# A change to a kernel

A Trainium2 kernel in raw Bass. Each change is traced through the code before it is run; then its result is given, and at the end why.

## The inputs

From the reference program:

~~~python
D_MODEL = 1024
BATCH = 1
SEQ = 256
DEPTH = 2
CHUNK = 64
MEM_LEN = 256
Q_BLOCK = 128
N_MIXERS = 2
DA_HEADS = 6
DA_HEAD_DIM = 64
DA_WIDTH = DA_HEADS * 2 * DA_HEAD_DIM
HG_HEADS = 6
HG_KEY_DIM = 128
HG_VAL_DIM = 128
HG_KEY_WIDTH = HG_HEADS * HG_KEY_DIM
HG_VAL_WIDTH = HG_HEADS * HG_VAL_DIM
MEM_HEADS = 4
MEM_HEAD_DIM = 64
MEM_WIDTH = MEM_HEADS * MEM_HEAD_DIM
MIX_WIDTH = DA_WIDTH + MEM_WIDTH
D_FF_DENSE = 2816
N_EXPERTS = 8
TOP_K = 2
D_FF_EXPERT = 3584
EPS = 1e-6
MASK_VALUE = -1e30
N_A = (DEPTH + 1) // 2
N_B = DEPTH // 2
F32 = jnp.float32
RET_HEADS = 4
RET_DK = 256
RET_DV = 512
RET_CHUNK = 128
MLA_HEADS = 8
MLA_NOPE = 128
MLA_ROPE = 64
MLA_V = 128
MLA_Q_RANK = 256
MLA_KV_RANK = 256
ATTN_Q_BLOCK = 128
MOBA_HEADS = 16
MOBA_DH = D_MODEL // MOBA_HEADS
MOBA_BLOCK = 256
MOBA_TOPK = 3
MOBA_Q_CHUNK = 32
ROPE_THETA = 10000.0
LN_EPS = 1e-5
RMS_EPS = 1e-6
NEG = -1e30
DN_ALPHA = (2.0 * DEPTH) ** 0.25
DN_BETA = (8.0 * DEPTH) ** -0.25
N_ODD = DEPTH // 2
def setup_inputs(seed=0):
    out = dict(first_inputs(seed))
    for name, value in second_inputs(seed + 1).items():
        if name != "x":
            out[name + "_2"] = value
    for name, value in third_inputs(seed + 2).items():
        if name != "x":
            out[name + "_3"] = value
    return out
def setup_inputs(seed=0):
    import zlib
    import numpy as np
    out = dict(_drawn_inputs(seed))
    spreads = {}
    factors = {'a_mem_norm': 8.0,
     'b_out_norm': 3.324,
     'b_mem_norm': 8.0,
     'q_norm_even_2': 8.0,
     'kv_norm_even_2': 8.0,
     'norm_post_3': 2.958,
     'mlstm_conv_b_3': 2.692}
    for name, (base, spread) in spreads.items():
        noise = np.random.default_rng([zlib.crc32(name.encode()), seed]).standard_normal(out[name].shape)
        drawn = base * np.exp(spread * noise) if base else spread * noise
        out[name] = __import__('jax').numpy.asarray(drawn.astype(out[name].dtype))
    for name, factor in factors.items():
        out[name] = (out[name] * factor).astype(out[name].dtype)
    return out
~~~

## The kernel

This version passes the check below. Parts that the changes do not touch are left out, as marked.

~~~python
from contextlib import ExitStack, contextmanager
import numpy as np
import concourse.bass as bass
from concourse import mybir
F32 = mybir.dt.float32
F32R = mybir.dt.float32r
I32 = mybir.dt.int32
U32 = mybir.dt.uint32
ACT = mybir.ActivationFunctionType
ALU = mybir.AluOpType
AX_X = mybir.AxisListType.X
ds = bass.ds
P = 128
S = 256
TT = S // P
D = 1024
# ... lines 17 to 23 stand in the diff
def constant_arrays():
    t = np.arange(S)
    c = {}
    c["ident"] = np.eye(P)
    c["upper"] = np.triu(np.ones((P, P)))
    c["ones"] = np.ones((P, P))
    def token_major(m):
        return m.reshape(TT, P, -1).transpose(1, 0, 2)
    causal = np.where(t[None, :] <= t[:, None], 0.0, NEG)
    c["causal"] = token_major(causal)
    allowed = (t[None, :] // 64) <= (t[:, None] // 64)
    dist = np.abs(t[:, None] - t[None, :]).astype(np.float32)
    biases = [np.where(allowed, -np.float32(s) * dist, NEG) for s in alibi_slopes(6)]
    c["alibi"] = np.stack([np.concatenate([b[P:, :], b[:P, :P]], 1) for b in biases], 1)
    rel = (t[None, :] - t[:, None]).astype(np.float64)
    log_g = np.log(1.0 - 2.0 ** (-5.0 - np.arange(4)))
    c["decay"] = np.stack([token_major(np.where(rel >= 0, np.exp(g * np.maximum(rel, 0)) / 16.0, 0.0))
                           for g in log_g], 1)
    j, tt = np.arange(P)[:, None], np.arange(P)[None, :]
    sums, masks = [np.where(j > tt, 1.0, 0.0)], []
    for half in (64, 32, 16, 8, 4, 2, 1):
        mid = (tt // (2 * half)) * 2 * half + half
        sums.append(np.where(tt >= mid, (j >= mid) & (j <= tt), (j > tt) & (j < mid)))
        s_, t_ = np.arange(P)[:, None], np.arange(P)[None, :]
        masks.append((s_ // (2 * half) == t_ // (2 * half)) & (s_ % (2 * half) < half) & (t_ % (2 * half) >= half))
    sums.append(np.where(j <= tt, 1.0, 0.0))
    masks.append(np.eye(P))
    c["levels"] = np.stack(sums, 1)
    c["level_masks"] = np.stack(masks, 1)
    pair = np.zeros((P, P))
    for i in range(0, P, 2):
        pair[i, i + 1], pair[i + 1, i] = -1.0, 1.0
    half = np.zeros((P, P))
    for b in (0, 64):
        for i in range(32):
            half[b + i, b + 32 + i], half[b + 32 + i, b + i] = -1.0, 1.0
    c["pair_rot"], c["half_rot"] = pair.T, half.T
    lin = np.linspace(0.0, 1.0, P, dtype=np.float32)
    ret = (np.float32(1.0) / (np.float32(10000.0) ** lin)).astype(np.float32)
    ang = (np.float32(1.0) / np.float32(10000.0) ** (np.arange(0, 64, 2, dtype=np.float32) / np.float32(64))
           ).astype(np.float32)
    c["freq"] = np.stack([np.repeat(ret[:64], 2), np.repeat(ret[64:], 2), np.tile(ang, 4)], 1)
    n_cmp = S // 16 - 1
    end = np.arange(n_cmp) * 16 + 31
    c["cmp_mask"] = token_major(np.where(end[None, :] <= t[:, None], 0.0, NEG))
    c["experts"] = np.tile(np.arange(8.0), (P, 1))
    c["slots"] = np.tile(np.arange(float(S)), (P, 1))
    return {k: np.ascontiguousarray(v.reshape(v.shape[0], -1), dtype=np.float32) for k, v in c.items()}
def column_table():
    rows, at = [], {}
    def add(key, name, offset, n):
        at[key] = sum(r[2] for r in rows)
        rows.append((name, offset, n))
    for key, n in (("a_norm_mix", 8), ("a_mem_norm", 8), ("b_norm_mix", 8), ("b_mem_norm", 8), ("dense_norm", 8),
                   ("moe_norm", 8), ("a_subln", 1), ("b_out_norm", 1), ("q_norm_even_2", 2), ("kv_norm_even_2", 2),
                   ("norm_pre_3", 8), ("mlstm_norm_3", 8), ("conf_ln_g_3", 8), ("conf_ln_b_3", 8),
                   ("conf_dw_b_3", 8), ("mlstm_conv_b_3", 16)):
        add(key, key, 0, n)
    add("shift", "b_ada_3", 0, 8)
    add("scale", "b_ada_3", 1024, 8)
    add("gate", "b_ada_3", 2048, 8)
    for key, off, n in (("qk", 0, 16), ("ao", 3072, 8), ("az", 4096, 8), ("ba", 5128, 8), ("bb", 6152, 8),
                        ("bz", 7176, 8), ("cq", 8200, 8), ("ckc", 9224, 2), ("cvc", 9480, 2), ("cks", 9736, 2),
                        ("ckw", 10248, 2), ("cz", 10784, 8), ("mg", 11808, 24)):
        add(key, "b_in_3", off, n)
    add("conv", "mlstm_conv_w_3", 0, 64)
    add("pe", "nsa_cmp_pe_3", 0, 64)
    add("dw", "conf_dw_w_3", 0, 248)
    return rows, at
COLUMN_ROWS, COL = column_table()
N_COLS = sum(r[2] for r in COLUMN_ROWS)
class Fields:
    pass
class Order:
    def __init__(self, eng, sem):
        self.eng, self.sem, self.n = eng, sem, 0
    def __call__(self, instruction):
        instruction.then_inc(self.sem, 1)
# ... lines 102 to 111 stand in the diff
def stage(k, name):
# ... lines 113 to 123 stand in the diff
    def whole(p):
        def part(a, b):
            rows = w[(k0 + a) * P:(k0 + b) * P, :].rearrange("(k p) c -> p k c", p=P)
            cols = c0 + p * width
            return (lambda slot: slot[:, a * width:b * width].rearrange("p (k c) -> p k c", k=b - a),
                    rows[:, :, ds(cols, width)])
        return [part(0, half), part(half, nk)]
    r = Fields()
    r.source = source or (src if callable(src) else lambda p: src)
    r.kind, r.src, r.evict, r.on, r.count, r.width, r.nk = kind, src, evict, on, count, width, nk
    r.acc, r.n, r.tiles, r.rows, r.loads, r.bias = acc, n, tiles, rows, loads or whole, bias
    r.split = isinstance(src, tuple)
    r.parts = (2 if width >= 2 * P else 1) if r.split else 0
    r.per_turn = SLOTS
    w_ = width // max(r.parts, 1)
    grid = lambda slot: slot[:, 0:nk * width].rearrange("p (k c) -> p k c", k=nk)
    r.by_rows = r.split and kind == "T" and r.parts == 2
    if r.by_rows:
        r.part_view = lambda slot, p, h: grid(slot)[:, h * (nk // 2):(h + 1) * (nk // 2), :]
        r.part_shape = lambda p: (nk // 2, width)
    else:
        r.part_view = lambda slot, p, h: grid(slot)[:, :, h * w_:(h + 1) * w_]
        r.part_shape = lambda p: (nk, w_)
    r.pieces = pieces
    return r
def grouped_loads(w, nk, outer, inner, pick):
    def loads(p):
        out = []
        for kk in range(nk):
            rows = pick(w[kk * P:(kk + 1) * P, :], p)
            out.append((lambda slot, kk=kk: slot[:, kk * outer * inner:(kk + 1) * outer * inner]
                        .rearrange("p (g c) -> p g c", g=outer), rows))
        return out
    return loads
def nonzero(value):
    return not isinstance(value, int) or value > 0
class Stream:
    def __init__(self, k):
        self.k = k
        self.jobs = []
        self.starts = []
        self.flat = []
        self.groups = self.halves = self.pairs = 0
        self.at = 0
    def add(self, runs):
        self.jobs.append(runs)
        self.starts.append(len(self.flat))
        for r in runs:
            r.first, r.group, r.halves, r.pairs = len(self.flat), self.groups, self.halves, self.pairs
            self.flat += [(r, p) for p in range(r.count)]
            self.groups += r.count // r.acc if r.kind not in ("experts", "routed") else 0
            self.halves += r.count * r.parts
            self.pairs += r.count * (r.parts == 2)
    def place(self, r, i, j):
        m, per = Fields(), r.per_turn
        m.r, m.j, m.i = r, j, i
        m.p = i * per + j
        m.number = i * per + (r.first + j)
        m.slot = (r.first + j) % SLOTS
        m.uses = i * (per // SLOTS) + (r.first + j) // SLOTS
        group = r.group + j // r.acc
        m.bank, m.before = group % SLOTS, i + group // SLOTS
        m.halves = i * (per * r.parts) + (r.halves + j * r.parts)
        m.pairs = i * (per * (r.parts == 2)) + (r.pairs + j * (r.parts == 2))
        return m
    def load(self, sp, r, i, j):
        m = self.place(r, i, j)
        if nonzero(m.uses):
            sp.wait_ge(self.k.panel_used, m.number - (SLOTS - 1))
        for dst, src in (r.loads(m.p) if r.kind != "experts" else r.expert_loads(i + j // r.per_turn, j % r.per_turn)):
            sp.dma_start(dst(self.k.ring[:, m.slot, :]), src).then_inc(self.k.panel_loaded[m.slot], 16)
    def load_range(self, sp, a, b):
        while a < b:
            r, p = self.flat[a]
            n = min(r.count - p, b - a)
            trips = n // r.per_turn if n >= 2 * r.per_turn and a >= SLOTS else 0
            if trips:
                with sp.Fori(0, trips) as i:
# ... lines 202 to 366 left out
            def _(sp):
                for dst, src in extra:
                    sp.dma_start(dst, src).then_inc(extra_loaded, 16)
                self.ahead(sp)
                if extra:
                    sp.wait_ge(extra_loaded, 16 * len(extra))
            @st.block.tensor
            def _(pe):
                beside = steps.get("pe")
                if features:
                    for c in range(DC):
                        turn(c)
                for r in runs:
                    if not beside and not features:
                        self.each(pe, r, lambda m: self.products(pe, m))
                        continue
                    for p in range(r.count):
                        self.products(pe, self.place(r, 0, p), by_chunk=features and r is runs[0] and p == 0)
                        if not beside:
                            continue
                        for step in beside.get(r.first - runs[0].first + p + 2, ()):
                            step()
            @st.block.scalar
            def _(act):
                self.each_with_next(act, runs, lambda m, halves=(0, 1): self.round_weights(act, m, halves),
                                    lambda m: evict(act, m, "act"), steps.get("act", {}))
            @st.block.vector
            def _(dve):
                self.each_with_next(dve, runs, lambda m, halves=(0, 1): self.rest_of_weights(dve, m, halves),
                                    lambda m: evict(dve, m, "dve"), steps.get("dve", {}), evict_first=norm)
            if "pool" in steps:
                @st.block.gpsimd
                def _(pool):
                    for step in steps["pool"]:
                        step()
# ... lines 402 to 426 left out
    return k.cols[:, COL[key] + c:COL[key] + c + 1]
def features_of(k, st, banks, x, out, gain, shift=None):
    nc = k.nc
    turned, high_ready, split = st.sem("turned"), st.sem("high_ready"), st.sem("features_split")
    def chunk(c):
        return k.ps[:, banks[c // 2], (c % 2) * S:(c % 2 + 1) * S]
    def turn(c):
        for t in range(TT):
            last = nc.tensor.matmul(chunk(c)[:, t * P:(t + 1) * P], x[:, t, c * P:(c + 1) * P], k.diag[:, t, :],
                                    start=True, stop=True)
        last.then_inc(turned, 1)
    def high(c):
        nc.scalar.wait_ge(turned, 2 * (c // 2) + 2)
        nc.scalar.activation(out[0][:, c, :], chunk(c), ACT.Identity, scale=gain(c),
                             bias=shift(c) if shift else 0.0).then_inc(high_ready, 1)
    def low(c):
        nc.vector.wait_ge(high_ready, 2 * (c // 2) + 2)
        hi = out[0][:, c, :].bitcast(F32)
        nc.vector.scalar_tensor_tensor(out[1][:, c, :], chunk(c), gain(c), hi, ALU.mult,
                                       ALU.subtract).then_inc(split, 1)
    return turn, high, low, split
def scales_of(k, st, eps=1e-6):
    nc = k.nc
    squares_summed, half_ready, root_ready = st.sem("squares_summed"), st.sem("half_ready"), st.sem("root_ready")
    scale_ready = st.sem("scale_ready")
    def squares(half, x, junk):
        if half:
            nc.scalar.wait_ge(squares_summed, 1)
        for t in range(TT):
            last = nc.scalar.activation(junk(t), x[:, t, half * 512:(half + 1) * 512], ACT.Square,
                                        accum_out=k.stat[:, 2 * half + t:2 * half + t + 1])
        last.then_inc(squares_summed, 1)
    def first_half():
        nc.vector.wait_ge(squares_summed, 1)
        nc.vector.tensor_scalar(k.stat[:, 4:6], k.stat[:, 0:2], 1.0 / D, eps, ALU.mult, ALU.add).then_inc(half_ready, 1)
    def roots():
        nc.scalar.wait_ge(squares_summed, 2)
        nc.scalar.wait_ge(half_ready, 1)
        for t in range(TT):
            last = nc.scalar.activation(k.stat[:, 6 + t:7 + t], k.stat[:, 2 + t:3 + t], ACT.Sqrt, scale=1.0 / D,
                                        bias=k.stat[:, 4 + t:5 + t])
        last.then_inc(root_ready, 1)
    def scales():
        nc.vector.wait_ge(root_ready, 1)
        nc.vector.reciprocal(k.stat[:, 6:8], k.stat[:, 6:8]).then_inc(scale_ready, 1)
        nc.vector.wait_ge(scale_ready, 1)
        for t in range(TT):
            nc.vector.tensor_scalar(k.diag[:, t, :], k.ident[:, :], k.stat[:, 6 + t:7 + t], None, ALU.mult)
    return squares, first_half, roots, scales
def residual_scales(k, st):
    squares, first_half, roots, scales = scales_of(k, st)
    run_ = k.stream.jobs[k.stream.at][0]
    junk = lambda t: k.ps[:, 6 + t, :]
    def added(half):
        m = k.stream.place(run_, 0, half)
        k.nc.scalar.wait_ge(k.group_read[m.bank], m.before + 1)
        squares(half, k.x, junk)
    return {"act": {2: [lambda: added(0)], 3: [lambda: added(1), roots]}, "dve": {2: [first_half], 3: [scales]}}
def input_scales(k, st):
    squares, first_half, roots, scales = scales_of(k, st)
    junk = lambda t: k.ps[:, 6 + t, :]
    return {"act": {3: [lambda: squares(0, k.x, junk), lambda: squares(1, k.x, junk)], 4: [roots]},
            "dve": {3: [first_half], 4: [scales]}}
def scaled_tokens(k, st, x, gain_row):
    def scale():
        for t in range(TT):
            k.nc.vector.scalar_tensor_tensor(k.xn[:, t, :], x[:, t, :], k.stat[:, 6 + t:7 + t], gain_row, ALU.mult,
                                             ALU.mult)
    return {"dve": {1: [scale]}}
def normed_features(k, name, x, out, gain=None, shift=None, eps=1e-6, second=None, zeros=None):
    nc = k.nc
    with stage(k, name) as st:
        squares_summed, mean_ready = st.sem("squares_summed"), st.sem("mean_ready")
        root_ready, scaled = st.sem("root_ready"), st.sem("scaled")
        transposed, dve_order = st.sem("transposed"), st.sem("dve_order")
        high_ready = st.sem("high_ready")
        y = k.xn if gain is not None else x
        split = isinstance(out, tuple)
        high = out[0] if split else out
# ... lines 506 to 514 stand in the diff
                for t in range(TT):
                    squares = k.ps[:, 4 + 2 * t:6 + 2 * t, :].rearrange("p b n -> p (b n)")
                    last = nc.scalar.activation(squares, x[:, t, :], ACT.Square, accum_out=k.stat[:, t:t + 1])
                last.then_inc(squares_summed, 1)
                act.wait_ge(mean_ready, 1)
                nc.scalar.activation(k.stat[:, 4:6], k.stat[:, 2:4], ACT.Sqrt).then_inc(root_ready, 1)
            for c in range(DC):
                act.wait_ge(transposed, c // 2 + 1)
                if gain is None:
                    last = nc.scalar.activation(high[:, c, :], chunk(c), ACT.Copy)
                else:
                    last = nc.scalar.activation(high[:, c, :], chunk(c), ACT.Identity, scale=gain(c),
                                                bias=shift(c) if shift else 0.0)
                if second:
                    last = nc.scalar.activation(second[0][0][:, c, :], chunk(c), ACT.Identity, scale=second[1](c))
                if c % 2:
                    last.then_inc(high_ready, 1)
        @st.block.vector
        def _(dve):
            o = Order(dve, dve_order)
            if gain is not None:
                dve.wait_ge(squares_summed, 1)
                nc.vector.tensor_scalar(k.stat[:, 2:4], k.stat[:, 0:2], 1.0 / D, eps, ALU.mult,
                                        ALU.add).then_inc(mean_ready, 1)
                dve.wait_ge(root_ready, 1)
                o(nc.vector.reciprocal(k.stat[:, 6:8], k.stat[:, 4:6]))
                for t in range(TT):
                    nc.vector.tensor_scalar(k.xn[:, t, :], x[:, t, :], k.stat[:, 6 + t:7 + t], None,
                                            ALU.mult).then_inc(scaled, 1)
            if not split:
                return
            for c in range(DC):
                dve.wait_ge(high_ready, c // 2 + 1)
                low, hi = out[1][:, c, :], out[0][:, c, :].bitcast(F32)
                if second:
                    nc.vector.scalar_tensor_tensor(second[0][1][:, c, :], chunk(c), second[1](c),
                                                   second[0][0][:, c, :].bitcast(F32), ALU.mult, ALU.subtract)
                if gain is None:
                    nc.vector.tensor_tensor(low, chunk(c), hi, ALU.subtract)
                elif shift is None:
                    nc.vector.scalar_tensor_tensor(low, chunk(c), gain(c), hi, ALU.mult, ALU.subtract)
                else:
                    o(nc.vector.tensor_scalar(chunk(c), chunk(c), gain(c), shift(c), ALU.mult, ALU.add))
                    nc.vector.tensor_tensor(low, chunk(c), hi, ALU.subtract)
        @st.block.tensor
        def _(pe):
            if gain is not None:
                pe.wait_ge(scaled, TT)
            for c in range(DC):
                for t in range(TT):
                    last = nc.tensor.transpose(k.ps[:, c // 2, (c % 2) * S + t * P:(c % 2) * S + (t + 1) * P],
                                               y[:, t, c * P:(c + 1) * P], k.ident[:, :])
                if c % 2:
                    last.then_inc(transposed, 1)
def feature_norm(k, name, x, heads, per, out, tmp, eps, pieces, center=False, gain=None, one_gain=None, shift=None,
                 gate=None):
    nc = k.nc
    with stage(k, name) as st:
        ones_ready, sums_ready = st.sem("ones_ready"), st.sem("sums_ready")
        centred, squared, squares_ready = st.sem("centred"), st.sem("squared"), st.sem("squares_ready")
        root_ready, dve_order, scaled = st.sem("root_ready"), st.sem("dve_order"), st.sem("scaled")
        silu_ready = st.sem("silu_ready")
        by_head = lambda y: y.rearrange("p (h g) n -> p h g n", h=heads)
        n = len(pieces)
        tokens = S if pieces[0][1] == (0, S) else P
        def of(y, p):
            (h0, h1), (t0, t1) = pieces[p]
            return by_head(y)[:, h0:h1, :, t0:t1]
        def sums(first_bank, p):
            (h0, h1), _ = pieces[p]
            return k.ps[:, first_bank + p % 2, 0:(h1 - h0) * tokens]
        def spread(row, p):
            (h0, h1), _ = pieces[p]
            return row.rearrange("p (h n) -> p h n", h=h1 - h0).unsqueeze(2).broadcast_to([P, h1 - h0, per, tokens])
        def root(p):
            (h0, h1), _ = pieces[p]
            return k.norm_row[:, (p % 2) * 512:(p % 2) * 512 + (h1 - h0) * tokens]
        @st.block.tensor
        def _(pe):
            pe.wait_ge(ones_ready, 1)
            def total(y, bank, p):
                (h0, h1), (t0, t1) = pieces[p]
                for h in range(h1 - h0):
                    for g in range(per):
                        last = nc.tensor.matmul(sums(bank, p)[:, h * tokens:(h + 1) * tokens], k.ones_n[:, :],
                                                y[:, (h0 + h) * per + g, t0:t1], start=(g == 0), stop=(g == per - 1))
                return last
            for s in range(n + 1):
                if s < n and center:
                    if s >= 2:
                        pe.wait_ge(centred, s - 1)
                    total(x, 0, s).then_inc(sums_ready, 1)
                if s >= 1:
                    pe.wait_ge(squared, s)
                    if s >= 3:
                        pe.wait_ge(root_ready, s - 2)
                    total(tmp, 4, s - 1).then_inc(squares_ready, 1)
# ... lines 612 to 921 left out
        def _(sp):
            for dst, src in extra:
                sp.dma_start(dst, src).then_inc(extra_loaded, 16)
            stream.ahead(sp)
            if extra:
                sp.wait_ge(extra_loaded, 16 * len(extra))
        if beside:
            @st.block.gpsimd
            def _(pool):
                for i in range(24):
                    request(i)
# ... lines 933 to 970 left out
        def _(act):
            def expert(e):
                def panel(c):
                    if c < gu:
                        act.wait_ge(k.panel_used, e * per + (r.first + c + 1))
                        if later(e, c // 2):
                            act.wait_ge(product_ready, e * gu + (c - 1))
                        nc.scalar.activation(gated[:, c % 2, :], k.ps[:, 2 * (c % 2), :],
                                             ACT.Silu).then_inc(silu_ready, 1)
                with_next(e, lambda m, halves=(0, 1): stream.round_weights(act, m, halves), panel)
            for c in range(DC):
                high(c)
            stream.open_stage(lambda m, halves: stream.round_weights(act, m, halves))
            over_experts(act, expert)
            for half in range(2):
                act.wait_ge(x_added, half + 1)
                squares(half, x, lambda t: k.ps[:, 2 * half + t, :])
            roots()
# ... lines 989 to 1530 left out
        def _(sp):
            for dst, src in pairs:
                sp.dma_start(dst, src).then_inc(loaded, 16)
            sp.wait_ge(loaded, 16 * len(pairs))
# ... lines 1535 to 1540 left out
        def _(act):
            for t in range(TT):
                squares = k.ps[:, 2 * t:2 * t + 2, :].rearrange("p b n -> p (b n)")
                last = nc.scalar.activation(squares, x[:, t, :], ACT.Square, accum_out=k.stat[:, t:t + 1])
            last.then_inc(squares_summed, 1)
            act.wait_ge(mean_ready, 1)
            nc.scalar.activation(k.stat[:, 4:6], k.stat[:, 2:4], ACT.Sqrt).then_inc(root_ready, 1)
        @st.block.vector
        def _(dve):
            o = Order(dve, dve_order)
            dve.wait_ge(squares_summed, 1)
            nc.vector.tensor_scalar(k.stat[:, 2:4], k.stat[:, 0:2], 1.0 / D, 1e-6, ALU.mult,
                                    ALU.add).then_inc(mean_ready, 1)
            dve.wait_ge(root_ready, 1)
            o(nc.vector.reciprocal(k.stat[:, 6:8], k.stat[:, 4:6]))
            for t in range(TT):
                nc.vector.scalar_tensor_tensor(out[:, t, :], x[:, t, :], k.stat[:, 6 + t:7 + t], gain_row,
                                               ALU.mult, ALU.mult)
# ... lines 1559 to 1610 left out
def setup(k, w, c, v):
# ... lines 1612 to 1626 left out
    with stage(k, "setup") as st:
        loaded, rows_loaded, lam_loaded = st.sem("loaded"), st.sem("rows_loaded"), st.sem("lam_loaded")
        zeroed, transposed, order = st.sem("zeroed"), st.sem("transposed"), st.sem("order")
# ... lines 1630 to 1632 left out
        def _(sp):
            sp.dma_start(k.x[:, :, :], w["x"].rearrange("(t p) d -> p t d", p=P)).then_inc(loaded, 16)
            sp.dma_start(v.mem_tok, w["mem"].rearrange("(t p) d -> p t d", p=P)).then_inc(loaded, 16)
            for dst, name in small:
                sp.dma_start(dst[:, :], c[name]).then_inc(loaded, 16)
            k.stream.load_range(sp, 0, SLOTS)
            sp.wait_ge(loaded, 16 * (2 + len(small)))
        @st.block.scalar
        def _(act):
            act.wait_ge(zeroed, 1)
            for dst, src in pieces[0::2]:
                act.dma_start(dst, src).then_inc(rows_loaded, 16)
            for i, name in enumerate(("a_lam_q1", "a_lam_k1", "a_lam_q2", "a_lam_k2")):
                act.dma_start(lam[:, i, :], w[name].flatten().partition_broadcast(P)).then_inc(lam_loaded, 16)
            act.wait_ge(lam_sums, 1)
            nc.scalar.activation(k.small[:, 2:4], k.small[:, 0:2], ACT.Exp).then_inc(lam_exps, 1)
        @st.block.gpsimd
        def _(pool):
            pool.wait_ge(zeroed, 1)
            for dst, src in pieces[1::2]:
                pool.dma_start(dst, src).then_inc(more_rows_loaded, 16)
        @st.block.tensor
        def _(pe):
            pe.wait_ge(rows_loaded, 16 * len(pieces[0::2]))
            pe.wait_ge(more_rows_loaded, 16 * len(pieces[1::2]))
            pe.wait_ge(loaded, 16 * (2 + len(small)))
            for i in range(5):
                last = nc.tensor.transpose(k.ps[:, i // 4, (i % 4) * P:(i % 4 + 1) * P], v.rows[:, i, :], k.ident[:, :])
            last.then_inc(transposed, 1)
        @st.block.vector
        def _(dve):
            o = Order(dve, order)
            nc.vector.memset(v.rows[:, 4, :], 0.0).then_inc(zeroed, 1)
# ... lines 1666 to 1701 left out
        def _(act):
            o = Order(act, act_order)
            nc.scalar.activation(v.k_tok.rearrange("p t n -> p (t n)"), fz, ACT.Sigmoid,
                                 scale=-1.0).then_inc(keys_ready, 1)
            o(nc.scalar.activation(t1, fz, ACT.Abs))
            o(nc.scalar.activation(t1, t1, ACT.Exp, scale=-1.0))
            nc.scalar.activation(t1, t1, ACT.Ln, bias=1.0).then_inc(log_ready, 1)
        @st.block.tensor
        def _(pe):
            for i in range(24):
                last = nc.tensor.matmul(k.ps[:, 6, i:i + 1], ada_sums[:, i * P:(i + 1) * P], k.ones[:, 0:1],
                                        start=True, stop=True)
            last.then_inc(ada_summed, 1)
            pe.wait_ge(keys_ready, 1)
            for h in range(HEADS1):
                for t in range(TT):
                    last = nc.tensor.transpose(k.ps[:, h // 2, (h % 2) * S + t * P:(h % 2) * S + (t + 1) * P],
                                               v.k_tok[:, t, h * P:(h + 1) * P], k.ident[:, :])
            last.then_inc(transposed, 1)
        @st.block.vector
        def _(dve):
            o = Order(dve, ada_order)
            dve.wait_ge(ada_summed, 1)
            o(nc.vector.tensor_tensor(ada, k.ps[:, 6, 0:24], k.cols[:, COL["shift"]:COL["shift"] + 24], ALU.add))
            nc.vector.scalar_tensor_tensor(ada[:, 8:16], ada[:, 8:16], 1.0,
                                           k.cols[:, COL["norm_pre_3"]:COL["norm_pre_3"] + 8], ALU.add, ALU.mult)
            dve.wait_ge(transposed, 1)
            nc.vector.tensor_copy(v.kT.rearrange("p c n -> p (c n)"),
                                  k.ps[:, 0:3, :].rearrange("p b n -> p (b n)"))
            dve.wait_ge(log_ready, 1)
            nc.vector.scalar_tensor_tensor(v.log_f.rearrange("p t n -> p (t n)"), fz, 0.0, t1, ALU.min,
                                           ALU.subtract)
# ... lines 1734 to 1785 left out
        def _(act):
            def copy_out(h):
                act.wait_ge(out_ready, h + 1)
                nc.scalar.activation(v.cat[:, h, :], k.ps[:, 7, (h % 2) * S:(h % 2 + 1) * S], ACT.Copy).then_inc(out_read, 1)
            for m in range(n):
                act.wait_ge(sums_ready, m + 1)
                if m >= 2:
                    act.wait_ge(decayed, m - 1)
                nc.scalar.activation(v.decays[:, (m % 2) * 8:(m % 2) * 8 + 8, :].rearrange("p l t -> p (l t)"),
                                     k.ps[:, 2 * (m % 2):2 * (m % 2) + 2, :].rearrange("p b n -> p (b n)"),
                                     ACT.Exp).then_inc(exp_done, 1)
                if m % 2 and m > 2:
                    copy_out((m - 3) // 2)
            copy_out(HEADS1 - 1)
# ... lines 1800 to 1967 left out
def rotation(k, st, pieces, partner, cos, sin, turned, first, tables_ready=None):
# ... lines 1969 to 2042 left out
        def _(dve):
            for h in range(RET_HEADS):
                dve.wait_ge(scores_ready, h + 1)
                if h >= 2:
                    dve.wait_ge(out_ready, h - 1)
                nc.vector.tensor_tensor(v.weights[:, 2 * (h % 2):2 * (h % 2) + 2, :],
                                        k.ps[:, h % 2, :].rearrange("p (b n) -> p b n", b=2),
                                        v.decay[:, 2 * h:2 * h + 2, :], ALU.mult).then_inc(decayed, 1)
        @st.block.scalar
        def _(act):
            for h in range(RET_HEADS):
                act.wait_ge(out_ready, h + 1)
                nc.scalar.activation(v.cat[:, 4 * h:4 * h + 4, :].rearrange("p c n -> p (c n)"),
                                     k.ps[:, 4 + 2 * (h % 2):6 + 2 * (h % 2), :].rearrange("p b n -> p (b n)"),
                                     ACT.Copy).then_inc(out_read, 1)
# ... lines 2058 to 2065 left out
        def _(sp):
            for dst, src in extra:
                sp.dma_start(dst, src).then_inc(extra_loaded, 16)
            if extra:
                sp.wait_ge(extra_loaded, 16 * len(extra))
        @st.block.scalar
        def _(act):
            act.dma_start(k.rows[:, 0, :], w_gain.partition_broadcast(P)).then_inc(loaded, 16)
            act.dma_start(k.rows[:, 1, :], w_bias.partition_broadcast(P)).then_inc(loaded, 16)
            act.wait_ge(mean_ready, 1)
            for t in range(TT):
                squares = k.ps[:, 4 + 2 * t:6 + 2 * t, :].rearrange("p b n -> p (b n)")
                last = nc.scalar.activation(squares, x[:, t, :], ACT.Square, bias=k.stat[:, 2 + t:3 + t],
                                            accum_out=k.stat[:, 4 + t:5 + t])
            last.then_inc(squares_summed, 1)
            act.wait_ge(variance_ready, 1)
            nc.scalar.activation(k.stat[:, 6:8], k.stat[:, 0:2], ACT.Sqrt).then_inc(root_ready, 1)
# ... lines 2083 to 2211 left out
def causal_conv(k, st, x_pad, out, taps, key, work, rounds, counts, bias=None, ready=None):
    n = out.shape[1]
    engine, sems = k.nc.vector, {}
    tap_done = st.sem("tap_done")
# ... lines 2216 to 2218 left out
    for c, _, t1 in work:
        sems[c] = (tap_done, position[(t1 - 1, c)] + 1)
# ... lines 2221 to 2235 left out
    return {"dve": spread_over([lambda tc=tc: step(*tc) for tc in order], counts)}, sems
# ... lines 2237 to 2353 left out
def conformer_conv(k, st, v, work, counts, ready=None):
    return causal_conv(k, st, v.u_pad, v.u, CONF_K, "dw", work, len(work), counts,
                       bias=lambda i: column(k, "conf_dw_b_3", i), ready=ready)[0]
def glu_steps(k, st, v):
# ... lines 2358 to 2360 left out
    def zeros():
# ... lines 2362 to 2371 left out
    steps["dve"] = {**steps["dve"], 0: [zeros], 3: [lambda: multiply(0)] + steps["dve"][3],
# ... lines 2373 to 2379 left out
        def _(dve):
            for j in range(2):
                for g in range(NSA_GROUPS):
                    t = v.ckv[:, 2 * j + g, :].rearrange("p (n l) -> p l n", l=16)
                    pe_ = k.cols[:, COL["pe"] + 32 * j:COL["pe"] + 32 * j + 32].unsqueeze(2)
                    for half in range(2):
                        nc.vector.tensor_tensor(
                            v.blocks[:, 32 * j + 16 * half:32 * j + 16 * half + 16, g * N_CMP:(g + 1) * N_CMP],
                            t[:, :, half:half + N_CMP],
                            pe_[:, 16 * half:16 * half + 16, :].broadcast_to([P, 16, N_CMP]), ALU.add)
        @st.block.scalar
        def _(act):
            act.dma_start(v.w2, w["nsa_cmp_w2_3"].rearrange("j (k p) c -> p (j k) c", p=P)).then_inc(loaded, 16)
            nc.scalar.activation(v.g3, v.g3, ACT.Sigmoid)
            act.wait_ge(loaded, 16)
# ... lines 2395 to 2399 left out
        def _(pe):
            n = 2 * N_CMP
            for c in range(4):
                last = nc.tensor.transpose(k.ps[:, 2, c * n:(c + 1) * n], v.hidden_tok[0:n, 0, c * P:(c + 1) * P],
                                           k.ident[0:n, 0:n])
            last.then_inc(turned, 1)
            pe.wait_ge(hidden_ready, 1)
            for c in range(2):
                last = nc.tensor.matmul(k.ps[:, 0, 0:2 * N_CMP], v.w2[:, c, :], v.hidden[:, c, :], start=(c == 0),
                                        stop=(c == 1))
            last.then_inc(ready, 1)
            for g in range(NSA_GROUPS):
                for c in range(2):
                    last = nc.tensor.matmul(k.ps[0:N_CMP, 1, g * P:(g + 1) * P],
                                            v.hidden[:, 2 + c, g * N_CMP:(g + 1) * N_CMP], v.w2[:, 2 + c, :],
                                            start=(c == 0), stop=(c == 1))
            last.then_inc(ready, 1)
        @st.block.vector
        def _(dve):
            dve.wait_ge(turned, 1)
            nc.vector.tensor_copy(v.hidden.rearrange("p c n -> p (c n)"),
                                  k.ps[:, 2, 0:8 * N_CMP]).then_inc(hidden_ready, 1)
            dve.wait_ge(ready, 1)
            nc.vector.tensor_copy(v.kc[:, 0, :], k.ps[:, 0, 0:2 * N_CMP])
            dve.wait_ge(ready, 2)
            nc.vector.tensor_copy(v.vc[0:N_CMP, :, :].rearrange("p g n -> p (g n)"), k.ps[0:N_CMP, 1, 0:2 * P])
# ... lines 2426 to 2451 left out
                                ALU.mult).then_inc(gains_ready, 1)
    return {"pe": {2: [spread]}, "dve": {3: [gains]}}
def add_gated(k, v):
    nc = k.nc
    with stage(k, "add_gated") as st:
        @st.block.vector
        def _(dve):
            nc.vector.tensor_tensor(k.x, k.x, v.o_tok, ALU.add)
def block3(k, w, c, v):
    s = k.stream
    normed_features(k, "norm_pre", k.x, k.h, lambda i: k.c_cols[:, 16 + i:17 + i],
                    lambda i: k.c_cols[:, 8 + i:9 + i], zeros=v.qk_pad[:, :, 0:QK_CONV - 1])
    s.stage("in_lstm", side=lambda st: qk_conv(k, st, v))
    mlstm(k, v)
    feature_norm(k, "mlstm_norm", v.ya, LSTM_HEADS, 2, v.ya, v.squares_a, 1e-5,
                 [((h, h + 1), WHOLE) for h in range(LSTM_HEADS)], center=True,
                 gain=lambda i: column(k, "mlstm_norm_3", i), gate=v.ao)
    s.stage("in_conv", side=lambda st: glu_steps(k, st, v))
    s.stage("in_sparse", side=lambda st: conformer_conv(
        k, st, v, [(c, 0, CONF_K) for c in (4, 5, 6, 7)],
        [(1, 4), (2, 18), (3, 18), (4, 18), (5, 8), (6, 8), (7, 8), (8, 8), (9, 2), (10, 18), (11, 14)]))
    compression_blocks(k, w, v)
    s.stage("compress", side=lambda st: conformer_conv(k, st, v, [(0, 0, CONF_K), (1, 0, CONF_K)],
                                                          [(0, 4), (1, 10), (2, 16), (3, 16), (4, 16)]))
    compressed_keys(k, v)
    feature_norm(k, "conformer_norm", v.u, 1, 8, v.yb, v.squares_b, 1e-5,
                 [((0, 1), (t * P, (t + 1) * P)) for t in range(TT)], center=True,
                 gain=lambda i: column(k, "conf_ln_g_3", i), shift=lambda i: column(k, "conf_ln_b_3", i), gate=v.bz)
    triangle = k.causal[:, 0:P]
    cmp_mask = k.cmp_mask[:, :].rearrange("p (t n) -> p t n", t=TT)
    groups = []
    for h in range(NSA_HEADS):
        g, q = h // (NSA_HEADS // NSA_GROUPS), v.cq[:, h, :]
        us = [unit([(q, v.kc[:, 0, g * N_CMP:(g + 1) * N_CMP])], lambda b, g=g: v.vc[0:N_CMP, g, :], P ** -0.5,
                   mask=cmp_mask, n=N_CMP, factor=v.g3[:, :, 3 * h], floor=True)]
        for i, (keys, vals) in enumerate(((v.ks, v.vs), (v.kw, v.vw))):
            us.append(unit([(q, keys[:, g, :])], lambda b, g=g, vals=vals: vals[:, b, g * P:(g + 1) * P], P ** -0.5,
                           mask=triangle, causal=True, factor=v.g3[:, :, 3 * h + 1 + i]))
        groups.append((us, 0, P, v.yc[:, h, :], v.cz[:, h, :]))
    attention(k, "sparse_attention", groups, v.work)
    s.stage("merge_gates")
    s.stage("branches", side=lambda st: merge_steps(k, st, v), source=v.branches,
            extra=[(k.rows[:, 0, :], w["norm_post_3"].flatten().partition_broadcast(P))])
    s.stage("out_merged", side=lambda st: gate_gains(k, st, v), source=[v.merged_parts])
    final_norm(k, v.o_tok, k.rows[:, 0, :], v.o_tok)
    add_gated(k, v)
AREA = 21250
def build(nc, w, c, out, parts=(1, 2, 3)):
    k = Fields()
    k.nc = nc
    def sb(name, shape, dt=F32):
        return nc.alloc_sbuf_tensor(name, shape, dt)
    k.ring = sb("ring", [P, SLOTS, SLOT])
    k.w_hi, k.w_lo = sb("w_hi", [P, 2, SLOT // 2], F32R), sb("w_lo", [P, 2, SLOT // 2], F32R)
    k.x, k.xn = sb("x_tokens", [P, TT, D])[:, :, :], sb("xn", [P, TT, D])[:, :, :]
    k.h = (sb("h_hi", [P, DC, S], F32R)[:, :, :], sb("h_lo", [P, DC, S], F32R)[:, :, :])
    base = nc.sbuf_base
    arena = sb("arena", [P, AREA])
    def pair_part(name, at, chunks):
        return nc.alloc_sbuf_tensor_at(name, [P, chunks, S], F32R, offset=arena_base + at * 4)[:, :, :]
    arena_base = -(-base // 32) * 32
    k.pair_part = pair_part
    k.halves_at = lambda name, at: nc.alloc_sbuf_tensor_at(name, [P, SLOT // 2], F32R, offset=arena_base + at * 4)[:, :]
    k.area = lambda at, chunks, n=S: arena[:, at:at + chunks * n].rearrange("p (c n) -> p c n", c=chunks)
    k.ident, k.ones, k.upper = sb("ident", [P, P]), sb("ones", [P, P]), sb("upper", [P, P])
    k.pair_rot, k.half_rot = sb("pair_rot", [P, P]), sb("half_rot", [P, P])
    k.ones_n, k.causal, k.freq = sb("ones_n", [P, P]), sb("causal", [P, TT * S]), sb("freq", [P, 3])
    k.cmp_mask, k.experts = sb("cmp_mask", [P, TT * 15]), sb("experts", [P, 8])[:, :]
    k.cols, k.rows = sb("cols", [P, 640]), k.xn
    k.norm_row = k.xn.rearrange("p t n -> p (t n)")
    k.diag = sb("diag", [P, TT, P])[:, :, :]
    k.stat, k.soft = sb("stat", [P, 8]), sb("soft", [P, 2, 8])[:, :, :]
    k.small, k.small_u = sb("small", [P, 64]), sb("small_u", [P, 16], U32)
    k.eps_cols, k.ones_row, k.neg_lam = sb("eps_cols", [P, 2]), sb("ones_row", [1, P]), sb("neg_lam", [P, TT])
    k.eps = lambda e: k.eps_cols[:, 0:1] if e == 1e-6 else k.eps_cols[:, 1:2]
    k.lam_in = k.xn[:, 0, 0:256].rearrange("p (i n) -> p i n", i=4)
    k.logits, k.expert_weights = sb("logits", [P, TT, 8])[:, :, :], sb("expert_weights", [P, TT, 8])[:, :, :]
    k.order = sb("order", [P, 8], I32)
    k.pos = sb("positions", [P, S], I32)
# ... lines 2531 to 2536 stand in the diff
    k.first_half_used = nc.alloc_semaphore("first_half_used")
    k.group_read = [nc.alloc_semaphore(f"group_read{i}") for i in range(SLOTS)]
    k.stream = Stream(k)
    v1 = plan_block1(k, w)
    v2 = plan_block2(k, w) if 2 in parts else None
    v3 = plan_block3(k, w) if 3 in parts else None
    if 1 not in parts:
        k.stream = Stream(k)
        v2 = plan_block2(k, w) if 2 in parts else None
        v3 = plan_block3(k, w) if 3 in parts else None
    assert nc.sbuf_base >= arena_base + 4 * AREA
    setup(k, w, c, v1)
    if 1 in parts:
        with nc.allow_non_contiguous_dma(reason="1024 values of c, one to a partition and chunk"):
            block1(k, w, c, v1)
    if 2 in parts:
        block2(k, w, c, v2, loads_block3(k, w, v3) if v3 else ())
    if 3 in parts:
        block3(k, w, c, v3)
    stored = nc.alloc_semaphore("stored")
    with stage(k, "store") as st:
        @st.block.sync
        def _(sp):
            sp.dma_start(out.rearrange("(t p) d -> p t d", p=P), k.x).then_inc(stored, 16)
            sp.wait_ge(stored, 16)
def laid_out(name, a):
    a = np.ascontiguousarray(a)
    if name in ("x", "mem"):
        return a.reshape(S, D)
    if name == "moe_w_gate_up":
        a = a.reshape(EXPERTS, DC, P, 2, GATE_PANELS, 256).transpose(0, 4, 2, 1, 3, 5)
        return np.ascontiguousarray(a).reshape(-1, SLOT)
    if name == "moe_w_down":
        a = a.reshape(EXPERTS, DOWN_PANELS, 4, P, D).transpose(0, 1, 3, 2, 4)
        return np.ascontiguousarray(a).reshape(-1, SLOT)
    if name.startswith("dense_w"):
        return a
    if a.ndim >= 3:
        return a.reshape(a.shape[1:])
    return a
def kernel(**inputs):
    import concourse.bacc as bacc
    from concourse.bass_utils import run_bass_kernel_spmd
    nc = bacc.Bacc("TRN2", target_bir_lowering=False, num_devices=1)
    arrays, w, c = {}, {}, {}
    for name, a in inputs.items():
        if name == "b_lb_logits":
            continue
        a = laid_out(name, a)
        arrays[f"in_{name}"] = a
        w[name] = nc.dram_tensor(f"in_{name}", a.shape, mybir.dt.from_np(a.dtype), kind="ExternalInput").ap()
    for name, a in constant_arrays().items():
        arrays[f"const_{name}"] = a
        c[name] = nc.dram_tensor(f"const_{name}", a.shape, F32, kind="ExternalInput").ap()
    out = nc.dram_tensor("out", [S, D], F32, kind="ExternalOutput").ap()
    build(nc, w, c, out)
    r = run_bass_kernel_spmd(nc, [arrays], core_ids=[0])
    return r.results[0]["out"].reshape(1, S, D)
~~~

## The check

Each version is built for the chip and then run in the instruction-level simulator with its race detector on. The run must end, and the outputs must be finite and agree with the reference within bounds. A version can fail by a data race, a semaphore race, a deadlock, NaN or inf, wrong values, a read of memory that it has not written, or a refusal by the build. The simulator fills memory that was never written with NaN and refuses most reads of bytes that still belong to an earlier tile.

## Change 1, to the kernel above

~~~diff
--- before.py
+++ after.py
@@ -17,7 +17,7 @@
 DC = D // P
 SLOTS = 3
 SLOT = 4096
-STAGE_SEMS = range(190, 232)
+STAGE_SEMS = (range(148, 190), range(190, 232))
 NEG = -1e30
 def alibi_slopes(n):
     return 2.0 ** (-8.0 * np.arange(1, n + 1) / n)
@@ -102,10 +102,10 @@
         self.n += 1
         self.eng.wait_ge(self.sem, self.n)
 class Stage:
-    def __init__(self, nc, block, stack):
-        self.nc, self.block, self.stack, self.n = nc, block, stack, 0
+    def __init__(self, nc, block, stack, sems):
+        self.nc, self.block, self.stack, self.sems, self.n = nc, block, stack, sems, 0
     def sem(self, name):
-        s = self.stack.enter_context(self.nc.semaphore(name, num=STAGE_SEMS[self.n]))
+        s = self.stack.enter_context(self.nc.semaphore(name, num=self.sems[self.n]))
         self.n += 1
         return s
 @contextmanager
@@ -113,11 +113,16 @@
     nc = k.nc
     with ExitStack() as stack:
         with nc.Block(no_gpsimd_drain=True) as block:
-            st = Stage(nc, block, stack)
+            if k.used_sems:
+                @block.gpsimd
+                def _(pool):
+                    pool.sem_clear(k.used_sems)
+            sems = STAGE_SEMS[k.stages % 2]
+            st = Stage(nc, block, stack, sems)
             st.name = name
             yield st
-        if st.n:
-            nc.all_engine_barrier(sems_to_clear=range(STAGE_SEMS[0], STAGE_SEMS[0] + st.n))
+        k.stages += 1
+        k.used_sems = range(sems[0], sems[0] + st.n) if st.n else None
 def run(kind, w, c0, src, evict, on="act", count=1, width=512, nk=DC, k0=0, acc=1, n=S, tiles=TT,
         rows=P, loads=None, bias=None, pieces=None, source=None):
     half = nk // 2
@@ -506,9 +511,11 @@
         def chunk(c):
             return k.ps[:, c // 2, (c % 2) * S:(c % 2 + 1) * S]
         if zeros is not None:
+            zeroed = st.sem("zeroed")
             @st.block.gpsimd
             def _(pool):
-                nc.gpsimd.memset(zeros, 0.0)
+                nc.gpsimd.memset(zeros, 0.0).then_inc(zeroed, 1)
+                pool.wait_ge(zeroed, 1)
         @st.block.scalar
         def _(act):
             if gain is not None:
@@ -2531,6 +2538,7 @@
     k.c_cols, k.lstm = sb("c_cols", [P, 32]), sb("lstm", [P, 56])
     k.i_f, k.g3 = sb("i_f", [P, TT, 8])[:, :, :], sb("g3", [P, TT, 24])[:, :, :]
     k.ps = nc.alloc_psum_tensor("ps", [P, 8, 512], F32)
+    k.stages, k.used_sems = 0, None
     k.panel_used = nc.alloc_semaphore("panel_used")
     k.panel_loaded = [nc.alloc_semaphore(f"panel_loaded{i}") for i in range(SLOTS)]
     k.hi_ready, k.lo_ready = nc.alloc_semaphore("hi_ready"), nc.alloc_semaphore("lo_ready")
~~~

### Trace

1. The hunks, in order.
 - `STAGE_SEMS` changes from one range, 190..231, to a pair: 148..189 and 190..231, 42 numbers each.
 - `Stage` receives its range as `sems`, and `sem` picks `self.sems[self.n]`.
 - `stage` drops `nc.all_engine_barrier(sems_to_clear=...)`. It adds a Pool function that clears the preceding stage's semaphores, chooses the range by `k.stages % 2`, and records `k.used_sems`.
 - `normed_features` gains a stage semaphore `zeroed`, an increment on the Pool memset, and a Pool wait.
 - `build` initialises `k.stages, k.used_sems = 0, None`.
 - No SBUF tensor, PSUM bank or shape changes.

2. Python names. `k.stages` is read first in `stage(k, "setup")`, which `setup(k, w, c, v1)` opens. The initialisation stands beside `k.ps`, earlier in `build`. The first test `if k.used_sems:` reads None and emits no clear. Later it reads a nonempty `range`, which is true. These names close.

3. Rotation by hand.
 - Stage 0 (setup): `sems` = 148..189. It takes at least the six semaphores printed, and afterwards `used_sems = range(148, 148 + n)`.
 - Stage 1: Pool clears 148..148+n-1, while the stage's own semaphores come from 190 upward. The clear touches none of the numbers that stage 1 waits on.
 - Stage 2: Pool clears stage 1's numbers from 190 and uses 148 upward, which were cleared during stage 1.
 - A middle stage 2q uses 148 upward and clears 190 upward; stage 2q+1 does the reverse.
 The clear always falls in the range that the running stage does not use.

4. What of a stage with no semaphores? At the tail, `final_norm` uses some range X. `add_gated` prints no `st.sem`, clears X, has `st.n` = 0 and leaves `used_sems` None. `store` then emits no clear and uses `stored`, which comes from `nc.alloc_semaphore`. In general, after an empty stage N+1, stage N+2 takes the range of stage N, which the empty stage cleared. No dirty number is reused.

5. With the explicit barrier gone, does anything order one stage's data before the next? The earlier version emitted that barrier only under `if st.n:`. Its `add_gated` has no stage semaphore, so only the `Block` exit stood between the DVE write `nc.vector.tensor_tensor(k.x, k.x, v.o_tok, ALU.add)` and the SP read `sp.dma_start(out.rearrange(...), k.x)`. Neither instruction carries a wait. Since that version passed under the race detector, the exit orders DVE completion before SP's next block. The same exit remains after every stage. The exception named in the code is Pool: `no_gpsimd_drain=True`.

6. Is Pool's compute therefore exposed? The printed Pool compute is `nc.gpsimd.memset(zeros, 0.0)` on `v.qk_pad[:, :, 0:QK_CONV - 1]`, which the `qk_conv` side of `in_lstm`, the next stage, takes as its padding. The Trainium skill's GPSIMD page says consecutive Pool instructions are no barrier between cores and that completion governs what waits on the instruction's semaphore. The new lines attach `.then_inc(zeroed, 1)` to the memset itself and add `pool.wait_ge(zeroed, 1)`. Pool cannot reach the block's end until the count is 1, meaning all eight cores have finished. A single increment meets a wait for 1, so it neither hangs nor passes early.

7. Other Pool work. In setup the Pool DMAs increment `more_rows_loaded`, and PE executes `pe.wait_ge(more_rows_loaded, 16 * len(pieces[1::2]))` in the same stage, so those transfers have landed before PE leaves. `request(i)` has its body among the left-out lines; whether it ends in a wait cannot be read. This remains a possible data race.

8. Could a clear arrive while an engine still waits on the old stage's number? Pool issues the clear inside the next block. If the exit joins all engines, every wait of the old stage has been passed, since waits precede each engine's arrival. Step 5 shows the join for DVE to SP; Pool's own part in it is not printed, and only its drain is named as omitted.
 Late increments matter as well. SP waits on setup's `loaded` and on `extra_loaded` before leaving, setup's `lam_loaded` feeds the sums before `lam_exps`, and compute increments fire on completion, which the other engines' drain covers. In setup `rows_loaded` is awaited by PE at its full count. An SP or ACT DMA increment left outstanding would equally have spoiled the earlier clear. No printed increment can land after the clear.

9. Is the clear ordered before reuse? The clear of range X stands first in Pool's program for stage N+1, and X is next incremented in stage N+2, after another block exit. Pool has to arrive there too. Whether an undrained Pool could pass the clear unfinished depends on how `sem_clear` is executed. The Trainium skill separates sequencer-only semaphore operations from engine instructions; a sequencer operation needs no engine drain to be done before a later one on that sequencer. On that reading the order holds for a whole stage.

10. Two functions on one engine. In stages with `zeros`, `steps["pool"]` or `request`, Pool now receives two `@block.gpsimd` functions: the clear, then the work. If a block kept only one, either the memset or the clear would vanish. If they are emitted as they are decorated, they run in sequence. The printed stages give no earlier instance of two on one engine, so this depends on the builder. The added `zeroed` lines sit in exactly such a stage, which has both functions.

11. Semaphore numbers. The hardware has 256, and both ranges lie inside. `panel_used`, three `panel_loaded`, `hi_ready`, `lo_ready`, `first_half_used`, three `group_read` and `stored` are placed by the allocator without a number. Whether any falls in 148..189 cannot be computed from the printed lines. A collision would appear as a build refusal or as a clear of a live counter such as `panel_used`.

12. Count in the altered stage. `normed_features` prints `squares_summed`, `mean_ready`, `root_ready`, `scaled`, `transposed`, `dve_order` and `high_ready`, which are seven; `zeroed` makes eight. Eight fits in 42, and `range(sems[0], sems[0] + st.n)` covers all eight for the next clear.

13. Weighing. No fault follows from the printed lines. The riskiest new access is the memset of the padding, now without the explicit barrier behind it; `pool.wait_ge(zeroed, 1)` closes it. The alternating ranges give each clear a full stage of separation. The remaining doubts are the allocator's numbers, a second Pool function in one block, and unseen Pool steps. The forecast is a pass; should it fail, a semaphore race or a refusal over numbers ranks ahead of a data race.

Verdict before the run: it passes the check (chance of passing: 70 in 100).

### Result

The version passed the check.

## Why change 1 passed

A near version failed with a data race:

~~~text
RaceCondition: Single-core race (core 0)
READ(arena) without proper synchronization with prior op WRITE(arena) which is Pool instruction #48, but this READ is only synchronized with Pool instructions through #4.
Prior Instruction I-22917 :  PL Memset out=[dt.float32@arena_set+9792:[[21250, 128], [259, 16], [1, 3]]] mode=Const constant=0 
[cut]
~~~

From that version to this one:

~~~diff
--- before.py
+++ after.py
@@ -512,7 +512,9 @@
             return k.ps[:, c // 2, (c % 2) * S:(c % 2 + 1) * S]
         if zeros is not None:
+            zeroed = st.sem("zeroed")
             @st.block.gpsimd
             def _(pool):
-                nc.gpsimd.memset(zeros, 0.0)
+                nc.gpsimd.memset(zeros, 0.0).then_inc(zeroed, 1)
+                pool.wait_ge(zeroed, 1)
         @st.block.scalar
         def _(act):
~~~

The place most likely to break was the Pool `nc.gpsimd.memset(zeros, 0.0)` in `normed_features`. The change removes `nc.all_engine_barrier(sems_to_clear=...)` after each stage that used semaphores, and the block is opened with `no_gpsimd_drain=True`, so its exit does not drain Pool. In the near version nothing waited on the memset. The message says so: the prior write is "PL Memset" on the arena, Pool instruction #48, with 3 elements in each of 16 rows. That shape fits `v.qk_pad[:, :, 0:QK_CONV - 1]`, the only `zeros` argument printed. The later read was "only synchronized with Pool instructions through #4".

The two added pieces close this. `.then_inc(zeroed, 1)` fires when the memset completes, and `pool.wait_ge(zeroed, 1)` holds Pool inside the stage until then. Whatever joins the engines at the block's exit then carries the memset's completion with it. The rule comes from the message and from the GPSIMD skill page: completion gates what waits on the instruction's semaphore, not what follows it in the queue.

The clears stay apart from live waits because `STAGE_SEMS[k.stages % 2]` alternates: a stage clears its predecessor's range while using the other. The reader in the message is cut; likely it is the `qk_conv` side of `in_lstm`.

The trace in hindsight. The forecast was right. Step 6 decided it: it named the memset, the next-stage reader and the wait that protects it. The near run confirms the memset and the need for the wait; the reader is cut from its message. Step 5 rested on inference from the passing kernel about what a block's exit orders, and step 9 on a reading of how `sem_clear` executes. Steps 7, 10 and 11 left doubts on unprinted lines or the builder. The pass settles them for the build and simulator: the unseen Pool steps raised no race, two Pool functions in one block were accepted, and the numbers 148 to 189 caused no failure. Behaviour on the chip is not run.

To carry over. When an explicit all-engine barrier is removed after blocks opened with `no_gpsimd_drain=True`, check that each Pool compute write read in a later stage is covered before that read, for example by a completion increment and a wait on it, or by an explicit Pool drain before the block ends.
